# A change to a kernel

A Trainium2 kernel in Tile for eight cores. Each change is traced through the code before it is run; then its result is given, and at the end why.

## The inputs

From the reference program:

~~~python
D_MODEL = 1024
BATCH = 1
SEQ = 256
DEPTH = 2
POOL_WINDOWS = (2, 4, 8, 16)
N_POOL_GROUPS = 4
POOL_GROUP_DIM = 64
POOL_WIDTH = N_POOL_GROUPS * POOL_GROUP_DIM
DIFF_HEADS = 6
DIFF_HEAD_DIM = 64
DIFF_V_DIM = 2 * DIFF_HEAD_DIM
DIFF_QK = 2 * DIFF_HEADS * DIFF_HEAD_DIM
DIFF_WIDTH = DIFF_HEADS * DIFF_V_DIM
DIFF_QBLOCK = 128
CONV_CH = 256
CONV_WIDTH = 31
MOBA_HEADS = 6
MOBA_HEAD_DIM = 128
MOBA_WIDTH = MOBA_HEADS * MOBA_HEAD_DIM
MOBA_BLOCK = 256
MOBA_TOPK = 3
MOBA_QCHUNK = 16
MIX_WIDTH = POOL_WIDTH + DIFF_WIDTH
AB_IN = POOL_WIDTH + 2 * DIFF_QK + DIFF_WIDTH
CD_IN = 2 * CONV_CH + 3 * MOBA_WIDTH
D_FF = -(-8 * D_MODEL // (3 * 256)) * 256
N_AB = (DEPTH + 1) // 2
N_CD = DEPTH // 2
EPS = 1e-6
NEG = -1e30
kernel_name = "hybrid_pool_diffattn_conformer_moba_trunk"
_drawn_inputs = setup_float32
def setup_float32(seed: int = 0) -> dict:
    key = jax.random.key(0)
    ks = jax.random.split(key, 20)
    f32 = jnp.float32
    def nrm(k, shape, s):
        return jax.random.normal(k, shape, f32) * s
    return {
        "x": nrm(ks[0], (BATCH, SEQ, D_MODEL), 1.0),
        "norm_mix_g": 1.0 + nrm(ks[1], (DEPTH, D_MODEL), 0.02),
        "norm_ffn_g": 1.0 + nrm(ks[2], (DEPTH, D_MODEL), 0.02),
        "norm_final_g": 1.0 + nrm(ks[3], (D_MODEL,), 0.02),
        "ab_w_in": nrm(ks[4], (N_AB, D_MODEL, AB_IN), D_MODEL ** -0.5),
        "ab_w_out": nrm(ks[5], (N_AB, MIX_WIDTH, D_MODEL), MIX_WIDTH ** -0.5),
        "pool_w": nrm(ks[6], (N_AB, N_POOL_GROUPS, POOL_GROUP_DIM, POOL_GROUP_DIM), POOL_GROUP_DIM ** -0.5),
        "pool_scale": 1.0 + nrm(ks[7], (N_AB, POOL_WIDTH), 0.02),
        "diff_lambda": nrm(ks[8], (N_AB, 4, DIFF_HEAD_DIM), 0.1),
        "diff_subln_g": 1.0 + nrm(ks[9], (N_AB, DIFF_V_DIM), 0.02),
        "cd_w_in": nrm(ks[10], (N_CD, D_MODEL, CD_IN), D_MODEL ** -0.5),
        "cd_w_out": nrm(ks[11], (N_CD, MIX_WIDTH, D_MODEL), MIX_WIDTH ** -0.5),
        "conv_w": nrm(ks[12], (N_CD, CONV_WIDTH, CONV_CH), CONV_WIDTH ** -0.5),
        "conv_b": nrm(ks[13], (N_CD, CONV_CH), 0.02),
        "conv_ln_g": 1.0 + nrm(ks[14], (N_CD, CONV_CH), 0.02),
        "conv_ln_b": nrm(ks[15], (N_CD, CONV_CH), 0.02),
        "ffn_w_gate": nrm(ks[16], (DEPTH, D_MODEL, D_FF), D_MODEL ** -0.5),
        "ffn_w_up": nrm(ks[17], (DEPTH, D_MODEL, D_FF), D_MODEL ** -0.5),
        "ffn_w_down": nrm(ks[18], (DEPTH, D_FF, D_MODEL), D_FF ** -0.5),
    }
def setup_float32(seed=0):
    import zlib
    import numpy as np
    out = dict(_drawn_inputs(seed))
    spreads = {}
    factors = {'norm_ffn_g': 3.253,
     'norm_final_g': 3.013,
     'pool_scale': 7.182,
     'diff_subln_g': 3.933,
     'conv_b': 5.781,
     'conv_ln_g': 8.0,
     'conv_ln_b': 8.0}
    for name, (base, spread) in spreads.items():
        noise = np.random.default_rng([zlib.crc32(name.encode()), seed]).standard_normal(out[name].shape)
        drawn = base * np.exp(spread * noise) if base else spread * noise
        out[name] = __import__('jax').numpy.asarray(drawn.astype(out[name].dtype))
    for name, factor in factors.items():
        out[name] = (out[name] * factor).astype(out[name].dtype)
    return out
def setup_inputs():
    return {k: jnp.asarray(v).astype(jnp.bfloat16) for k, v in setup_float32(0).items()}
~~~

## The kernel

This version passes the check below.

~~~python
import numpy as np
import ml_dtypes
import concourse.bass as bass
from concourse import mybir
AF = mybir.ActivationFunctionType
ALU = mybir.AluOpType
AX = mybir.AxisListType
BF = mybir.dt.bfloat16
F32 = mybir.dt.float32
ALL = ("core_a", "core_b", "hbm")
EPS = 1e-6
WINDOWS = (2, 4, 8, 16)
def input_shard_spec():
    return {
        "ab_w_out": (None, None, ALL),
        "cd_w_out": (None, None, ALL),
        "ffn_w_gate": (None, None, ALL),
        "ffn_w_up": (None, None, ALL),
        "ffn_w_down": (None, ALL, None),
    }
def _bf(a):
    return np.ascontiguousarray(a.astype(ml_dtypes.bfloat16))
def _consts():
    i = np.arange(128)
    ident = np.eye(128, dtype=np.float32)
    mask = np.where(i[None, :] <= i[:, None], 0.0, -1e30).astype(np.float32)
    c1 = _bf(np.concatenate([ident, mask], axis=1))
    bands = []
    s, t = i[:, None], i[None, :]
    for w in WINDOWS:
        inside = ((t - s) >= 0) & ((t - s) < w)
        first = np.where(inside, 1.0 / np.minimum(t + 1, w), 0.0) - ident
        own = np.where(inside, 1.0 / w, 0.0) - ident
        prev = np.where((t + 128 - s) < w, 1.0 / w, 0.0)
        bands += [first, own, prev]
    cband = _bf(np.concatenate(bands, axis=1))
    wide = np.zeros((128, 15 * 128), np.float32)
    wide[:, 7 * 128:8 * 128] = ident
    sel = np.zeros((128, 8, 128), np.float32)
    for p in range(128):
        for c in range(8):
            sel[p, c, (p % 16) * 8 + c] = 1.0
    same = (i[:, None] // 8 == i[None, :] // 8).astype(np.float32)
    spread = (np.arange(8)[:, None] == (i[None, :] % 8)).astype(np.float32)
    return dict(c1=c1, cband=cband, wide=_bf(wide), sel=_bf(sel.reshape(128, 1024)),
                same=np.ascontiguousarray(same), spread=_bf(spread))
def kernel(tc, ins, outs):
    nc = tc.nc
    groups = [list(range(8))]
    pid = nc.partition_id()
    cst = {k: nc.inline_tensor(v, name="cst_" + k) for k, v in _consts().items()}
    x = ins["x"][0]
    out = outs[0][0]
    from contextlib import ExitStack
    with ExitStack() as es:
        pool = es.enter_context(tc.sbuf_pool(name="sbuf", bufs=1))
        wk = es.enter_context(tc.sbuf_pool(name="work", bufs=2))
        pa = es.enter_context(tc.psum_pool(name="pacc", bufs=4))
        pt = es.enter_context(tc.psum_pool(name="ptr", bufs=2))
        ps = es.enter_context(tc.psum_pool(name="pst", bufs=2))
        names = ["y0", "h0", "r0", "n0", "y1", "h1"]
        land = {(n, X): pool.tile([128, 8, 128], BF, name=f"l_{n}_{X}") for n in names for X in (0, 1)}
        for X in (0, 1):
            land["r1", X] = pool.tile([128, 1024], BF, name=f"l_r1_{X}")
            land["o", X] = pool.tile([128, 8, 128], BF, name=f"l_o_{X}")
        xt = [pool.tile([128, 1024], BF, name=f"x{X}") for X in (0, 1)]
        for X in (0, 1):
            nc.sync.dma_start(out=xt[X][:], in_=x[X * 128:(X + 1) * 128, :])
        keys = [(n, X) for n in names + ["r1", "o"] for X in (0, 1)]
        with tc.collective(replica_groups=groups, shared_outs=[land[k][:] for k in keys], sems=len(keys)) as cc:
            sem = dict(zip(keys, cc.sems))
            def prog(role):
                _role(nc, tc, cc, sem, land, pool, wk, pa, pt, ps, ins, cst, xt, x, out, pid, role)
            with tc.If(pid == 0) as c0:
                prog(0)
            with c0.Else():
                with tc.If(pid == 1) as c1:
                    prog(1)
                with c1.Else():
                    prog(2)
def _role(nc, tc, cc, sem, land, pool, wk, pa, pt, ps, ins, cst, xt, x, out, pid, role):
    attn = role == 2
    mm = nc.tensor.matmul
    act = nc.scalar.activation
    V = nc.vector
    nc.scalar.preload_act_table_set("natural_log_exp_and_others")
    def sb(shape, dtype, name):
        return pool.tile(shape, dtype, name=f"{name}")
    def tmp(shape, dtype, tag):
        return wk.tile(shape, dtype, name=tag)
    def acc(n=512):
        return pa.tile([128, n], F32, name="acc")
    def tr(n=1024):
        return pt.tile([128, n], BF, name="tr")
    def small(n=512):
        return ps.tile([128, n], F32, name="st")
    c1 = sb([128, 256], BF, "c1")
    nc.scalar.dma_start(out=c1[:], in_=cst["c1"][:, :])
    ident, mask = c1[:, 0:128], c1[:, 128:256]
    nv = 33 if attn else 103
    vr = sb([128, 128], BF, "vr")
    nc.scalar.dma_start(out=vr[0:16, :], in_=ins["norm_mix_g"][:, :].rearrange("a (k p) -> (a k) p", p=128))
    nc.scalar.dma_start(out=vr[16:32, :], in_=ins["norm_ffn_g"][:, :].rearrange("a (k p) -> (a k) p", p=128))
    nc.scalar.dma_start(out=vr[32:33, :], in_=ins["diff_subln_g"][:, :])
    if not attn:
        for r0, n in ((33, "pool_scale"), (35, "conv_b"), (37, "conv_ln_g"), (39, "conv_ln_b")):
            nc.scalar.dma_start(out=vr[r0:r0 + 2, :], in_=ins[n][:, :].rearrange("a (k p) -> (a k) p", p=128))
        nc.scalar.dma_start(out=vr[41:103, :], in_=ins["conv_w"][0].rearrange("a (k p) -> (a k) p", p=128))
    def wload(eng, name, src, k=8):
        f = src.shape[1]
        t = sb([128, k, f], BF, name)
        eng.dma_start(out=t[:], in_=src.rearrange("(k p) f -> p k f", p=128))
        return t
    w0, w1 = ins["ab_w_in"][0], ins["cd_w_in"][0]
    if attn:
        win0 = sb([128, 8, 384], BF, "win0")
        for j, base in enumerate((256 - 256, 256 + 768 - 256, 256 + 1536 - 256)):
            nc.sync.dma_start(
                out=win0[:, :, j * 128:(j + 1) * 128],
                in_=w0[:, bass.ds(pid * 128 + base, 128)].rearrange("(k p) f -> p k f", p=128))
    else:
        win0 = wload(nc.sync, "win0", w0[:, role * 128:(role + 1) * 128])
    xc = sb([128, 2, 128], BF, "xc")
    xcol = x[:, bass.ds(pid * 128, 128)] if attn else x[:, role * 128:(role + 1) * 128]
    nc.sync.dma_start(out=xc[:], in_=xcol.rearrange("(k p) f -> p k f", p=128))
    if attn:
        lam_r = sb([128, 256], BF, "lam_r")
        nc.scalar.dma_start(out=lam_r[:], in_=ins["diff_lambda"][:, :, :].rearrange("a b c -> a (b c)").partition_broadcast(128)
                            if False else ins["diff_lambda"][0].flatten().partition_broadcast(128))
    else:
        bands = sb([128, 2, 3, 128], BF, "bands")
        nc.scalar.dma_start(out=bands[:], in_=cst["cband"][:, role * 768:(role + 1) * 768].rearrange("p (g k t) -> p g k t", g=2, k=3))
        pw = sb([128, 128], BF, "pw")
        nc.gpsimd.memset(pw[:], 0.0)
        for g in (0, 1):
            nc.scalar.dma_start(out=pw[g * 64:(g + 1) * 64, g * 64:(g + 1) * 64], in_=ins["pool_w"][0, 2 * role + g])
    wo0 = wload(nc.sync, "wo0", ins["ab_w_out"][0])
    wg, wu, wd = [None, None], [None, None], [None, None]
    def load_ffn(l):
        wg[l] = wload(nc.sync, f"wg{l}", ins["ffn_w_gate"][l])
        wu[l] = wload(nc.sync, f"wu{l}", ins["ffn_w_up"][l])
        d = ins["ffn_w_down"][l]
        t = sb([128, 3, 1024], BF, f"wd{l}")
        nc.sync.dma_start(out=t[:, 0:2, :], in_=d[0:256, :].rearrange("(k p) f -> p k f", p=128))
        nc.sync.dma_start(out=t[0:96, 2, :], in_=d[256:352, :])
        wd[l] = t
    load_ffn(0)
    if attn:
        win1 = sb([128, 8, 384], BF, "win1")
        for j, base in enumerate((512 - 256, 512 + 768 - 256, 512 + 1536 - 256)):
            nc.sync.dma_start(
                out=win1[:, :, j * 128:(j + 1) * 128],
                in_=w1[:, bass.ds(pid * 128 + base, 128)].rearrange("(k p) f -> p k f", p=128))
    else:
        win1 = wload(nc.sync, "win1", w1[:, 0:512])
    wo1 = wload(nc.sync, "wo1", ins["cd_w_out"][0])
    load_ffn(1)
    er = sb([128, 1024], BF, "er")
    wide = cst["wide"]
    nc.sync.dma_start(out=er[:], in_=wide[:, bass.ds(896 - pid * 128, 1024)] if attn else wide[:, 896 - role * 128:1920 - role * 128])
    sel = sb([128, 8, 128], BF, "sel")
    nc.sync.dma_start(out=sel[:], in_=cst["sel"][:, :].rearrange("p (c m) -> p c m", c=8))
    same = sb([128, 128], F32, "same")
    nc.sync.dma_start(out=same[:], in_=cst["same"][:, :])
    spread = sb([8, 128], BF, "spread")
    nc.sync.dma_start(out=spread[:], in_=cst["spread"][:, :])
    g8 = sb([8, 128], BF, "g8")
    nc.sync.dma_start(out=g8[:], in_=ins["norm_final_g"][:].rearrange("(c f) -> c f", f=128))
    ones = sb([128, 128], BF, "ones")
    V.memset(ones[:], 1.0)
    eps = sb([128, 1], F32, "eps")
    V.memset(eps[:], EPS)
    vp = tr()
    nc.tensor.transpose(vp[:, 0:nv], vr[0:nv, :], ident[0:nv, 0:nv])
    vec = sb([128, 104], F32, "vec")
    V.tensor_copy(vec[:, 0:nv], vp[:, 0:nv])
    if attn:
        gsub = sb([128, 1], F32, "gsub")
        V.tensor_scalar(gsub[:], vec[:, 32:33], 0.8, None, op0=ALU.mult)
        lp = sb([128, 2, 64], F32, "lp")
        lr = lam_r[:].rearrange("p (a b c) -> p a b c", a=2, b=2)
        V.tensor_tensor(lp[:], lr[:, :, 0, :], lr[:, :, 1, :], op=ALU.mult)
        ls = sb([128, 2], F32, "ls")
        V.tensor_reduce(ls[:], lp[:], axis=AX.X, op=ALU.add)
        le = sb([128, 2], F32, "le")
        act(le[:], ls[:], AF.Exp)
        nlam = sb([128, 1], F32, "nlam")
        V.scalar_tensor_tensor(nlam[:], le[:, 1:2], -0.2, le[:, 0:1], op0=ALU.add, op1=ALU.subtract)
    def fold(eng, w, col):
        for k in range(8):
            eng.tensor_scalar(w[:, k, :], w[:, k, :], vec[:, col + k:col + k + 1], None, op0=ALU.mult)
    h = [sb([128, 128], F32, f"h{X}") for X in (0, 1)]
    xcp = tr()
    for X in (0, 1):
        nc.tensor.transpose(xcp[:, X * 128:(X + 1) * 128], xc[:, X, :], ident)
    for X in (0, 1):
        V.tensor_copy(h[X][:], xcp[:, X * 128:(X + 1) * 128])
    def send(key, src, **pat):
        inc = cc.remote_dma_broadcast_einops(land[key][:], src, remote_sem=sem[key], **pat)
        cc.wait_inc(sem[key], inc, acquire=[land[key][:]])
    def gather(n, X, src):
        send((n, X), src, repeat="R p f -> S p R f")
    def token_stats(src, want):
        sq = tmp([128, 8, 128], BF, "sq")
        act(sq[:, 0:3, :], src[:, 0:3, :], AF.Square)
        V.tensor_tensor(sq[:, 3:8, :], src[:, 3:8, :], src[:, 3:8, :], op=ALU.mult)
        ss = small()
        for k in range(8):
            mm(ss[:, 0:1], sq[:, k, :], ones[:, 0:1], start=(k == 0), stop=(k == 7))
        return stats_from(ss[:, 0:1], 1.0 / 1024, want)
    def stats_from(ss, scale, want):
        L = tmp([128, 1], F32, "L")
        act(L[:], ss, AF.Ln, bias=eps[:], scale=scale)
        res = []
        for e in want:
            r = tmp([128, 1], F32, f"r{abs(int(e * 2))}")
            act(r[:], L[:], AF.Exp, scale=e)
            res.append(r)
        return res
    kT, vS = [None, None], [None, None]
    qz = [None, None]
    if attn:
        for X in (0, 1):
            qz[X] = sb([128, 2, 128], BF, f"qz{X}")
            V.memset(qz[X][:], 0.0)
    def qkv(X, src, win, rstd, qscale, l):
        p = acc()
        for k in range(8):
            mm(p[:, 0:384], src[:, k, :], win[:, k, :], start=(k == 0), stop=(k == 7))
        q = tmp([128, 256], BF, "qk")
        V.tensor_scalar(q[:], p[:, 0:256], rstd[:], None, op0=ALU.mult)
        v = sb([128, 128], BF, f"v{l}{X}")
        act(v[:], p[:, 256:384], AF.Copy, scale=rstd[:])
        t = tr()
        for j in (0, 1):
            nc.tensor.transpose(t[:, j * 128:(j + 1) * 128], q[:, j * 128:(j + 1) * 128], ident)
        qT = sb([128, 128], BF, f"qT{l}{X}")
        k_ = sb([128, 128], BF, f"kT{l}{X}")
        V.tensor_copy(k_[:], t[:, 128:256])
        kT[X], vS[X] = k_, v
        if l == 1:
            act(qT[:], t[:, 0:128], AF.Copy, scale=qscale)
            return [qT[:]]
        for u in (0, 1):
            rows = slice(u * 64, (u + 1) * 64)
            act(qz[X][rows, u, :], t[rows, 0:128], AF.Copy, scale=qscale)
        return [qz[X][:, u, :] for u in (0, 1)]
    def softmax(X, qT, subs):
        nk = 128 * (X + 1)
        s = acc()
        sv = s[:, 0:subs * nk].rearrange("p (s k) -> p s k", s=subs)
        for u in range(subs):
            for kt in range(X + 1):
                o = sv[:, u, kt * 128:(kt + 1) * 128]
                mm(o, qT[u], kT[kt][:], start=True, stop=(kt != X))
                if kt == X:
                    mm(o, ident, mask, start=False, stop=True)
        nm = tmp([128, subs], F32, f"nm{subs}")
        V.tensor_reduce(nm[:], sv, axis=AX.X, op=ALU.max, negate=True)
        P = tmp([128, subs, nk], BF, f"P{subs}{X}")
        sm = tmp([128, subs], F32, f"sm{subs}")
        for u in range(subs):
            act(P[:, u, :], sv[:, u, :], AF.Exp, bias=nm[:, u:u + 1], accum_out=sm[:, u:u + 1])
        ri = tmp([128, subs], F32, f"ri{subs}")
        V.reciprocal(ri[:], sm[:])
        return P, ri
    def transposed(a, n, tag):
        t = tr()
        for j in range(n):
            nc.tensor.transpose(t[:, j * 128:(j + 1) * 128], a[:, j * 128:(j + 1) * 128], ident)
        o = tmp([128, n, 128], BF, tag)
        V.tensor_copy(o[:].rearrange("p a b -> p (a b)"), t[:, 0:n * 128])
        return o
    xT = [None, None]
    def l0_pre(X):
        sq = tmp([128, 1024], BF, "xsq")
        ss = tmp([128, 1], F32, "xss")
        act(sq[:], xt[X][:], AF.Square, accum_out=ss[:])
        (r,) = stats_from(ss[:], 1.0 / 1024, [-0.5])
        t = tr()
        for k in range(8):
            nc.tensor.transpose(t[:, k * 128:(k + 1) * 128], xt[X][:, k * 128:(k + 1) * 128], ident)
        xT[X] = sb([128, 8, 128], BF, f"xT{X}")
        V.tensor_tensor(xT[X][:], t[:].rearrange("p (k t) -> p k t", k=8),
                        vec[:, 0:8].unsqueeze(2).to_broadcast([128, 8, 128]), op=ALU.mult)
        return r
    def l0_attn(X):
        r = l0_pre(X)
        qT = qkv(X, xT[X], win0, r, 0.125, 0)
        P, ri = softmax(X, qT, 2)
        nk = 128 * (X + 1)
        r1 = tmp([128, 1], F32, "r1n")
        V.tensor_tensor(r1[:], ri[:, 1:2], nlam[:], op=ALU.mult)
        t1 = tmp([128, nk], BF, f"t1{X}")
        V.tensor_scalar(t1[:], P[:, 1, :], r1[:], None, op0=ALU.mult)
        a = tmp([128, nk], BF, f"a{X}")
        V.scalar_tensor_tensor(a[:], P[:, 0, :], ri[:, 0:1], t1[:], op0=ALU.mult, op1=ALU.add)
        aT = transposed(a, X + 1, f"aT{X}")
        o = small()
        for kt in range(X + 1):
            mm(o[:, 0:128], aT[:, kt, :], vS[kt][:], start=(kt == 0), stop=(kt == X))
        sq = tmp([128, 128], BF, "osq")
        ss = tmp([128, 1], F32, "oss")
        act(sq[:], o[:, 0:128], AF.Square, accum_out=ss[:])
        (rr,) = stats_from(ss[:], 1.0 / 128, [-0.5])
        y = tmp([128, 128], BF, "y")
        V.tensor_scalar(y[:], o[:, 0:128], rr[:], None, op0=ALU.mult)
        t = tr()
        nc.tensor.transpose(t[:, 0:128], y[:], ident)
        yT = sb([128, 128], BF, f"yT0{X}")
        V.tensor_scalar(yT[:], t[:, 0:128], gsub[:], None, op0=ALU.mult)
        gather("y0", X, yT[:])
    uS = [None, None]
    def l0_pool(X):
        r = l0_pre(X)
        p = acc()
        for k in range(8):
            mm(p[:, 0:128], xT[X][:, k, :], win0[:, k, :], start=(k == 0), stop=(k == 7))
        u = sb([128, 128], BF, f"u{X}")
        V.tensor_scalar(u[:], p[:, 0:128], r[:], None, op0=ALU.mult)
        uS[X] = u
        dT = small()
        for g in (0, 1):
            cols = slice(g * 64, (g + 1) * 64)
            if X == 0:
                mm(dT[cols, 0:128], uS[0][:, cols], bands[:, g, 0, :], start=True, stop=True)
            else:
                mm(dT[cols, 0:128], uS[0][:, cols], bands[:, g, 2, :], start=True, stop=False)
                mm(dT[cols, 0:128], uS[1][:, cols], bands[:, g, 1, :], start=False, stop=True)
        d = tmp([128, 128], BF, "dT")
        V.tensor_copy(d[:], dT[:, 0:128])
        yp = small()
        mm(yp[:, 0:128], pw[:], d[:], start=True, stop=True)
        yT = sb([128, 128], BF, f"yT0{X}")
        sc = vec[:, 33 + role:34 + role]
        V.tensor_scalar(yT[:], yp[:, 0:128], sc, None, op0=ALU.mult)
        gather("y0", X, yT[:])
    hb = {}
    def out_proj(X, l):
        Y = land[f"y{l}", X]
        p = small()
        w = wo0 if l == 0 else wo1
        for k in range(8):
            if l == 1 and k < 2:
                rhs = Y[:, 0:2, k * 64:(k + 1) * 64]
                o = p[:, 0:128].rearrange("p (a b) -> p a b", a=2)
            else:
                rhs, o = Y[:, k, :], p[:, 0:128]
            mm(o, w[:, k, :], rhs, start=(k == 0), stop=(k == 7))
        hn = sb([128, 128], BF, f"hb{l}{X}")
        V.tensor_tensor(hn[:], p[:, 0:128], h[X][:], op=ALU.add)
        hb[l, X] = hn
        gather(f"h{l}", X, hn[:])
        if l == 0:
            V.tensor_tensor(h[X][:], p[:, 0:128], h[X][:], op=ALU.add)
    def silu_parts(out_, g, nr, r2, u, n, tagp):
        e = tmp([128, n], F32, tagp + "e")
        act(e[:], g, AF.Exp, scale=nr[:])
        gs = tmp([128, n], F32, tagp + "gs")
        V.tensor_scalar(gs[:], g, r2[:], None, op0=ALU.mult)
        gu = tmp([128, n], F32, tagp + "gu")
        V.tensor_tensor(gu[:], u, gs[:], op=ALU.mult)
        div(out_, gu[:], e[:], tagp, n)
    def div(out_, num, e, tagp, n):
        e1 = tmp([128, n], F32, tagp + "e1")
        V.tensor_scalar(e1[:], e, 1.0, None, op0=ALU.add)
        rc = tmp([128, n], F32, tagp + "rc")
        V.reciprocal(rc[:], e1[:])
        V.tensor_tensor(out_, num, rc[:], op=ALU.mult)
    def ffn(X, l):
        H = land[f"h{l}", X]
        r, r2 = token_stats(H, [-0.5, -1.0])
        nr = tmp([128, 1], F32, "nr")
        V.tensor_scalar(nr[:], r[:], -1.0, None, op0=ALU.mult)
        g, u = acc(), acc()
        for k in range(8):
            mm(g[:, 0:352], H[:, k, :], wg[l][:, k, :], start=(k == 0), stop=(k == 7))
        for k in range(8):
            mm(u[:, 0:352], H[:, k, :], wu[l][:, k, :], start=(k == 0), stop=(k == 7))
        a = tmp([128, 352], BF, "fa")
        silu_parts(a[:], g[:, 0:352], nr, r2, u[:, 0:352], 352, "f")
        t = tr()
        for j in (0, 1):
            nc.tensor.transpose(t[:, j * 128:(j + 1) * 128], a[:, j * 128:(j + 1) * 128], ident)
        nc.tensor.transpose(t[0:96, 256:384], a[:, 256:352], ident)
        aT = tmp([128, 3, 128], BF, "faT")
        V.tensor_copy(aT[:, 0:2, :].rearrange("p a b -> p (a b)"), t[:, 0:256])
        V.tensor_copy(aT[0:96, 2, :], t[0:96, 256:384])
        kk = [128, 128, 96]
        part = sb([128, 8, 128], BF, f"part{l}{X}")
        if l == 0:
            for half in (0, 1):
                p = acc()
                for dt in range(4):
                    c = (half * 4 + dt) * 128
                    for j in range(3):
                        mm(p[:, dt * 128:(dt + 1) * 128], wd[l][0:kk[j], j, c:c + 128], aT[0:kk[j], j, :],
                           start=(j == 0), stop=(j == 2))
                dst = part[:, half * 4:half * 4 + 4, :].rearrange("p a b -> p (a b)")
                if half == 0:
                    act(dst, p[:], AF.Copy)
                else:
                    V.tensor_copy(dst, p[:])
            send(("r0", X), part[:], rearrange="R p S f -> S p R f")
        else:
            pf = part[:].rearrange("p a b -> p (a b)")
            for half in (0, 1):
                p = acc()
                c = slice(half * 512, half * 512 + 512)
                mm(p[:], hb[1, X][:], er[:, c], start=True, stop=False)
                for j in range(3):
                    mm(p[:], aT[0:kk[j], j, :], wd[l][0:kk[j], j, c], start=False, stop=(j == 2))
                if half == 0:
                    act(pf[:, c], p[:], AF.Copy)
                else:
                    V.tensor_copy(pf[:, c], p[:])
            send(("r1", X), pf, rearrange="R (S t) f -> S (R t) f")
    def reduce0(X):
        R = land["r0", X]
        p = small()
        for k in range(8):
            mm(p[:, 0:128], ident, R[:, k, :], start=(k == 0), stop=(k == 7))
        hn = sb([128, 128], BF, f"hn{X}")
        V.tensor_tensor(hn[:], p[:, 0:128], h[X][:], op=ALU.add)
        gather("n0", X, hn[:])
        V.tensor_tensor(h[X][:], p[:, 0:128], h[X][:], op=ALU.add)
    def l1_attn(X):
        H = land["n0", X]
        (r,) = token_stats(H, [-0.5])
        qT = qkv(X, H, win1, r, 128 ** -0.5, 1)
        P, ri = softmax(X, qT, 1)
        nk = 128 * (X + 1)
        a = tmp([128, nk], BF, f"a{X}")
        V.tensor_scalar(a[:], P[:, 0, :], ri[:], None, op0=ALU.mult)
        aT = transposed(a, X + 1, f"aT{X}")
        o = small()
        for kt in range(X + 1):
            mm(o[:, 0:128], vS[kt][:], aT[:, kt, :], start=(kt == 0), stop=(kt == X))
        yT = sb([128, 128], BF, f"yT1{X}")
        V.tensor_copy(yT[:], o[:, 0:128])
        gather("y1", X, yT[:])
    def l1_conv(X):
        t0 = X * 128 + role * 64
        lo = max(t0 - 30, 0)
        n, pad = t0 + 64 - lo, 30 - (t0 - lo)
        segs = []
        pos = lo
        while pos < t0 + 64:
            hx = pos // 128
            end = min((hx + 1) * 128, t0 + 64)
            segs.append((hx, pos - hx * 128, end - pos, pos - lo))
            pos = end
        sq = tmp([128, 8, 94], BF, "csq")
        ss = small()
        pr = [acc(), acc()]
        for hx, s, m, o in segs:
            H = land["n0", hx]
            V.tensor_tensor(sq[:, :, o:o + m], H[:, :, s:s + m], H[:, :, s:s + m], op=ALU.mult)
            for k in range(8):
                mm(ss[:, o:o + m], ones[:], sq[:, k, o:o + m], start=(k == 0), stop=(k == 7))
            for c in range(4):
                for k in range(8):
                    mm(pr[c // 2][:, (c % 2) * 94 + o:(c % 2) * 94 + o + m], win1[:, k, c * 128:(c + 1) * 128],
                       H[:, k, s:s + m], start=(k == 0), stop=(k == 7))
        L = tmp([128, 94], F32, "cL")
        act(L[:, 0:n], ss[:, 0:n], AF.Ln, bias=eps[:], scale=1.0 / 1024)
        R = tmp([128, 94], F32, "cR")
        act(R[:, 0:n], L[:, 0:n], AF.Exp, scale=-0.5)
        Rb = R[:, 0:n].unsqueeze(1).to_broadcast([128, 2, n])
        uv = pr[0][:, 0:188].rearrange("p (c t) -> p c t", c=2)[:, :, 0:n]
        bv = pr[1][:, 0:188].rearrange("p (c t) -> p c t", c=2)[:, :, 0:n]
        br = tmp([128, 2, 94], F32, "cbr")
        V.tensor_tensor(br[:, :, 0:n], bv, Rb, op=ALU.mult)
        e = tmp([128, 2, 94], F32, "ce")
        act(e[:, :, 0:n], br[:, :, 0:n], AF.Exp, scale=-1.0)
        ur = tmp([128, 2, 94], F32, "cur")
        V.tensor_tensor(ur[:, :, 0:n], uv, Rb, op=ALU.mult)
        e1 = tmp([128, 2, 94], F32, "ce1")
        V.tensor_scalar(e1[:, :, 0:n], e[:, :, 0:n], 1.0, None, op0=ALU.add)
        rc = tmp([128, 2, 94], F32, "crc")
        V.reciprocal(rc[:, :, 0:n], e1[:, :, 0:n])
        hg = tmp([128, 2, 94], BF, "chg")
        if pad:
            V.memset(hg[:, :, 0:pad], 0.0)
        V.tensor_tensor(hg[:, :, pad:94], ur[:, :, 0:n], rc[:, :, 0:n], op=ALU.mult)
        cp = acc()
        for c in (0, 1):
            for j in range(31):
                mm(cp[:, c * 64:(c + 1) * 64], diag[:, j, c, :], hg[:, c, j:j + 64], start=(j == 0), stop=(j == 30))
        cf = tmp([128, 2, 64], F32, "cf")
        cb = tmp([128, 2, 64], BF, "cb")
        for c in (0, 1):
            act(cf[:, c, :], cp[:, c * 64:(c + 1) * 64], AF.Identity, bias=vec[:, 35 + c:36 + c])
            V.tensor_scalar(cb[:, c, :], cp[:, c * 64:(c + 1) * 64], vec[:, 35 + c:36 + c], None, op0=ALU.add)
        mu = small()
        for c in (0, 1):
            mm(mu[:, 0:64], on256[:], cb[:, c, :], start=(c == 0), stop=(c == 1))
        d = tmp([128, 2, 64], F32, "cd")
        V.tensor_tensor(d[:], cf[:], mu[:, 0:64].unsqueeze(1).to_broadcast([128, 2, 64]), op=ALU.subtract)
        dq = tmp([128, 2, 64], BF, "cdq")
        act(dq[:], d[:], AF.Square)
        va = small()
        for c in (0, 1):
            mm(va[:, 0:64], on256[:], dq[:, c, :], start=(c == 0), stop=(c == 1))
        L2 = tmp([128, 64], F32, "cL2")
        act(L2[:], va[:, 0:64], AF.Ln, bias=eps[:])
        rs = tmp([128, 64], F32, "crs")
        act(rs[:], L2[:], AF.Exp, scale=-0.5)
        z = tmp([128, 2, 64], F32, "cz")
        V.tensor_tensor(z[:], d[:], rs[:].unsqueeze(1).to_broadcast([128, 2, 64]), op=ALU.mult)
        zz = tmp([128, 2, 64], F32, "czz")
        for c in (0, 1):
            V.tensor_scalar(zz[:, c, :], z[:, c, :], vec[:, 37 + c:38 + c], vec[:, 39 + c:40 + c], op0=ALU.mult, op1=ALU.add)
        ez = tmp([128, 2, 64], F32, "cez")
        act(ez[:], zz[:], AF.Exp, scale=-1.0)
        yT = sb([128, 128], BF, f"yT1{X}")
        fl = lambda t: t[:].rearrange("p a b -> p (a b)")
        div(yT[:], fl(zz), fl(ez), "cz", 128)
        gather("y1", X, yT[:])
    def final(X):
        R = land["r1", X]
        p = small()
        for c in range(8):
            mm(p[:, 0:128], sel[:, c, :], R[:, c * 128:(c + 1) * 128], start=(c == 0), stop=(c == 7))
        sq = tmp([128, 128], F32, "zsq")
        ss = tmp([128, 1], F32, "zss")
        act(sq[:], p[:, 0:128], AF.Square, accum_out=ss[:])
        tot = small()
        mm(tot[:, 0:1], same[:], ss[:], start=True, stop=True)
        (r,) = stats_from(tot[:, 0:1], 1.0 / 1024, [-0.5])
        o = sb([128, 128], BF, f"o{X}")
        V.scalar_tensor_tensor(o[:], p[:, 0:128], r[:], gf[:], op0=ALU.mult, op1=ALU.mult)
        gather("o", X, o[:])
        if role == 0:
            dst = out[X * 128:(X + 1) * 128, :].rearrange("(R t) (c f) -> (t c) R f", R=8, f=128) if False else \
                out[X * 128:(X + 1) * 128, :].flatten().rearrange("(R p f) -> p R f", R=8, p=128)
            nc.sync.dma_start(out=dst, in_=land["o", X][:])
    mixer0 = l0_attn if attn else l0_pool
    mixer1 = l1_attn if attn else l1_conv
    mixer0(0)
    mixer0(1)
    fold(nc.gpsimd, wg[0], 16)
    fold(V, wu[0], 16)
    out_proj(0, 0)
    out_proj(1, 0)
    if not attn:
        diag = sb([128, 31, 2, 128], BF, "diag")
        for j in range(31):
            for c in (0, 1):
                V.tensor_scalar(diag[:, j, c, :], ident, vec[:, 41 + 2 * j + c:42 + 2 * j + c], None, op0=ALU.mult)
        on256 = sb([128, 128], BF, "on256")
        V.memset(on256[:], 1.0 / 256)
    ffn(0, 0)
    fold(V, win1, 8)
    fold(nc.gpsimd, wg[1], 24)
    fold(nc.gpsimd, wu[1], 24)
    ffn(1, 0)
    gp = small()
    mm(gp[:, 0:128], spread[:], g8[:], start=True, stop=True)
    gf = sb([128, 128], F32, "gf")
    V.tensor_copy(gf[:], gp[:, 0:128])
    reduce0(0)
    reduce0(1)
    mixer1(0)
    mixer1(1)
    out_proj(0, 1)
    out_proj(1, 1)
    ffn(0, 1)
    ffn(1, 1)
    final(0)
    final(1)
~~~

## The check

Each version is built for the chip and then run in the instruction-level simulator with its race detector on. The run must end, and the outputs must be finite and agree with the reference within bounds. A version can fail by a data race, a semaphore race, a deadlock, NaN or inf, wrong values, a read of memory that it has not written, or a refusal by the build. The simulator fills memory that was never written with NaN and refuses most reads of bytes that still belong to an earlier tile. Tile gives a tile its slot at its first write; tiles of one tag take their slots in the order in which the code first writes them, while other ready work may be reordered; a deadlock over slots is found when the kernel is built.

## Change 1, to the kernel above

~~~diff
--- before.py
+++ after.py
@@ -66,7 +66,10 @@
         xt = [pool.tile([128, 1024], BF, name=f"x{X}") for X in (0, 1)]
         for X in (0, 1):
             nc.sync.dma_start(out=xt[X][:], in_=x[X * 128:(X + 1) * 128, :])
-        keys = [(n, X) for n in names + ["r1", "o"] for X in (0, 1)]
+        for n in ("h0", "n0", "h1"):
+            for X in (0, 1):
+                land[n + "s", X] = pool.tile([128, 8, 1], F32, name=f"l_{n}s_{X}")
+        keys = list(land)
         with tc.collective(replica_groups=groups, shared_outs=[land[k][:] for k in keys], sems=len(keys)) as cc:
             sem = dict(zip(keys, cc.sems))
             def prog(role):
@@ -83,7 +86,7 @@
     mm = nc.tensor.matmul
     act = nc.scalar.activation
     V = nc.vector
-    nc.scalar.preload_act_table_set("natural_log_exp_and_others")
+    nc.scalar.preload_act_table_set("exp_and_others")
     def sb(shape, dtype, name):
         return pool.tile(shape, dtype, name=f"{name}")
     def tmp(shape, dtype, tag):
@@ -97,27 +100,36 @@
     c1 = sb([128, 256], BF, "c1")
     nc.scalar.dma_start(out=c1[:], in_=cst["c1"][:, :])
     ident, mask = c1[:, 0:128], c1[:, 128:256]
-    nv = 33 if attn else 103
+    nv = 12 if attn else 82
     vr = sb([128, 128], BF, "vr")
-    nc.scalar.dma_start(out=vr[0:16, :], in_=ins["norm_mix_g"][:, :].rearrange("a (k p) -> (a k) p", p=128))
-    nc.scalar.dma_start(out=vr[16:32, :], in_=ins["norm_ffn_g"][:, :].rearrange("a (k p) -> (a k) p", p=128))
-    nc.scalar.dma_start(out=vr[32:33, :], in_=ins["diff_subln_g"][:, :])
+    def own(src):
+        return src[:, bass.ds(pid * 128, 128)] if attn else src[:, role * 128:(role + 1) * 128]
+    nc.scalar.dma_start(out=vr[0:8, :], in_=ins["norm_mix_g"][0].rearrange("(k p) -> k p", p=128))
+    nc.scalar.dma_start(out=vr[8:9, :], in_=own(ins["norm_ffn_g"][0:1, :]))
+    nc.scalar.dma_start(out=vr[9:10, :], in_=own(ins["norm_mix_g"][1:2, :]))
+    nc.scalar.dma_start(out=vr[10:11, :], in_=own(ins["norm_ffn_g"][1:2, :]))
+    nc.scalar.dma_start(out=vr[11:12, :], in_=ins["diff_subln_g"][:, :])
     if not attn:
-        for r0, n in ((33, "pool_scale"), (35, "conv_b"), (37, "conv_ln_g"), (39, "conv_ln_b")):
+        for r0, n in ((12, "pool_scale"), (14, "conv_b"), (16, "conv_ln_g"), (18, "conv_ln_b")):
             nc.scalar.dma_start(out=vr[r0:r0 + 2, :], in_=ins[n][:, :].rearrange("a (k p) -> (a k) p", p=128))
-        nc.scalar.dma_start(out=vr[41:103, :], in_=ins["conv_w"][0].rearrange("a (k p) -> (a k) p", p=128))
+        nc.scalar.dma_start(out=vr[20:82, :], in_=ins["conv_w"][0].rearrange("a (k p) -> (a k) p", p=128))
     def wload(eng, name, src, k=8):
         f = src.shape[1]
         t = sb([128, k, f], BF, name)
-        eng.dma_start(out=t[:], in_=src.rearrange("(k p) f -> p k f", p=128))
+        for k0 in range(0, k, 4):
+            eng.dma_start(out=t[:, k0:k0 + 4, :], in_=src[k0 * 128:(k0 + 4) * 128, :].rearrange("(k p) f -> p k f", p=128))
         return t
     w0, w1 = ins["ab_w_in"][0], ins["cd_w_in"][0]
+    def load_qkv(name, w, base):
+        t = sb([128, 8, 384], BF, name)
+        v = w[:, base:base + 2304].rearrange("(k p) (j c) -> p k j c", p=128, j=3)
+        for k in range(0, 8, 2):
+            for j in range(3):
+                nc.sync.dma_start(out=t[:, k:k + 2, j * 128:(j + 1) * 128],
+                                  in_=w[k * 128:(k + 2) * 128, bass.ds(pid * 128 + (base + j * 768 - 256), 128)].rearrange("(k p) f -> p k f", p=128))
+        return t
     if attn:
-        win0 = sb([128, 8, 384], BF, "win0")
-        for j, base in enumerate((256 - 256, 256 + 768 - 256, 256 + 1536 - 256)):
-            nc.sync.dma_start(
-                out=win0[:, :, j * 128:(j + 1) * 128],
-                in_=w0[:, bass.ds(pid * 128 + base, 128)].rearrange("(k p) f -> p k f", p=128))
+        win0 = load_qkv("win0", w0, 256)
     else:
         win0 = wload(nc.sync, "win0", w0[:, role * 128:(role + 1) * 128])
     xc = sb([128, 2, 128], BF, "xc")
@@ -141,16 +153,13 @@
         wu[l] = wload(nc.sync, f"wu{l}", ins["ffn_w_up"][l])
         d = ins["ffn_w_down"][l]
         t = sb([128, 3, 1024], BF, f"wd{l}")
-        nc.sync.dma_start(out=t[:, 0:2, :], in_=d[0:256, :].rearrange("(k p) f -> p k f", p=128))
+        for k0 in (0, 1):
+            nc.sync.dma_start(out=t[:, k0, :], in_=d[k0 * 128:(k0 + 1) * 128, :])
         nc.sync.dma_start(out=t[0:96, 2, :], in_=d[256:352, :])
         wd[l] = t
     load_ffn(0)
     if attn:
-        win1 = sb([128, 8, 384], BF, "win1")
-        for j, base in enumerate((512 - 256, 512 + 768 - 256, 512 + 1536 - 256)):
-            nc.sync.dma_start(
-                out=win1[:, :, j * 128:(j + 1) * 128],
-                in_=w1[:, bass.ds(pid * 128 + base, 128)].rearrange("(k p) f -> p k f", p=128))
+        win1 = load_qkv("win1", w1, 512)
     else:
         win1 = wload(nc.sync, "win1", w1[:, 0:512])
     wo1 = wload(nc.sync, "wo1", ins["cd_w_out"][0])
@@ -168,15 +177,13 @@
     nc.sync.dma_start(out=g8[:], in_=ins["norm_final_g"][:].rearrange("(c f) -> c f", f=128))
     ones = sb([128, 128], BF, "ones")
     V.memset(ones[:], 1.0)
-    eps = sb([128, 1], F32, "eps")
-    V.memset(eps[:], EPS)
     vp = tr()
     nc.tensor.transpose(vp[:, 0:nv], vr[0:nv, :], ident[0:nv, 0:nv])
-    vec = sb([128, 104], F32, "vec")
+    vec = sb([128, 84], F32, "vec")
     V.tensor_copy(vec[:, 0:nv], vp[:, 0:nv])
     if attn:
         gsub = sb([128, 1], F32, "gsub")
-        V.tensor_scalar(gsub[:], vec[:, 32:33], 0.8, None, op0=ALU.mult)
+        V.tensor_scalar(gsub[:], vec[:, 11:12], 0.8, None, op0=ALU.mult)
         lp = sb([128, 2, 64], F32, "lp")
         lr = lam_r[:].rearrange("p (a b c) -> p a b c", a=2, b=2)
         V.tensor_tensor(lp[:], lr[:, :, 0, :], lr[:, :, 1, :], op=ALU.mult)
@@ -186,9 +193,6 @@
         act(le[:], ls[:], AF.Exp)
         nlam = sb([128, 1], F32, "nlam")
         V.scalar_tensor_tensor(nlam[:], le[:, 1:2], -0.2, le[:, 0:1], op0=ALU.add, op1=ALU.subtract)
-    def fold(eng, w, col):
-        for k in range(8):
-            eng.tensor_scalar(w[:, k, :], w[:, k, :], vec[:, col + k:col + k + 1], None, op0=ALU.mult)
     h = [sb([128, 128], F32, f"h{X}") for X in (0, 1)]
     xcp = tr()
     for X in (0, 1):
@@ -200,23 +204,37 @@
         cc.wait_inc(sem[key], inc, acquire=[land[key][:]])
     def gather(n, X, src):
         send((n, X), src, repeat="R p f -> S p R f")
-    def token_stats(src, want):
-        sq = tmp([128, 8, 128], BF, "sq")
-        act(sq[:, 0:3, :], src[:, 0:3, :], AF.Square)
-        V.tensor_tensor(sq[:, 3:8, :], src[:, 3:8, :], src[:, 3:8, :], op=ALU.mult)
+    mhalf = sb([128, 1], F32, "mhalf")
+    V.memset(mhalf[:], -0.5)
+    def rsqrt(ss, scale, tag):
+        m = tmp([128, 1], F32, tag + "m")
+        V.tensor_scalar(m[:], ss, scale, EPS, op0=ALU.mult, op1=ALU.add)
+        r = tmp([128, 1], F32, tag + "r")
+        nc.gpsimd.tensor_tensor(r[:], m[:], mhalf[:], op=ALU.pow)
+        return r
+    hgp = {}
+    def prescale(X, col):
+        t = sb([128, 128], F32, f"hgp{col}{X}")
+        V.tensor_scalar(t[:], h[X][:], vec[:, col:col + 1], None, op0=ALU.mult)
+        hgp[X] = t
+    def publish(n, X, p, col):
+        hn = sb([128, 128], F32, f"h_{n}{X}")
+        V.tensor_tensor(hn[:], p, h[X][:], op=ALU.add)
+        hg = sb([128, 128], BF, f"hg_{n}{X}")
+        V.scalar_tensor_tensor(hg[:], p, vec[:, col:col + 1], hgp[X][:], op0=ALU.mult, op1=ALU.add)
+        gather(n, X, hg[:])
+        sq = tmp([128, 128], BF, "sq")
+        act(sq[:], hn[:], AF.Square)
         ss = small()
-        for k in range(8):
-            mm(ss[:, 0:1], sq[:, k, :], ones[:, 0:1], start=(k == 0), stop=(k == 7))
-        return stats_from(ss[:, 0:1], 1.0 / 1024, want)
-    def stats_from(ss, scale, want):
-        L = tmp([128, 1], F32, "L")
-        act(L[:], ss, AF.Ln, bias=eps[:], scale=scale)
-        res = []
-        for e in want:
-            r = tmp([128, 1], F32, f"r{abs(int(e * 2))}")
-            act(r[:], L[:], AF.Exp, scale=e)
-            res.append(r)
-        return res
+        mm(ss[:, 0:1], sq[:], ones[:, 0:1], start=True, stop=True)
+        st = sb([128, 1], F32, f"st_{n}{X}")
+        V.tensor_copy(st[:], ss[:, 0:1])
+        gather(n + "s", X, st[:])
+        h[X] = hn
+    def token_rstd(n, X):
+        ss = tmp([128, 1], F32, "tss")
+        V.tensor_reduce(ss[:], land[n + "s", X][:].rearrange("p r b -> p (r b)"), axis=AX.X, op=ALU.add)
+        return rsqrt(ss[:], 1.0 / 1024, "t")
     kT, vS = [None, None], [None, None]
     qz = [None, None]
     if attn:
@@ -276,7 +294,7 @@
         sq = tmp([128, 1024], BF, "xsq")
         ss = tmp([128, 1], F32, "xss")
         act(sq[:], xt[X][:], AF.Square, accum_out=ss[:])
-        (r,) = stats_from(ss[:], 1.0 / 1024, [-0.5])
+        r = rsqrt(ss[:], 1.0 / 1024, "x")
         t = tr()
         for k in range(8):
             nc.tensor.transpose(t[:, k * 128:(k + 1) * 128], xt[X][:, k * 128:(k + 1) * 128], ident)
@@ -302,7 +320,7 @@
         sq = tmp([128, 128], BF, "osq")
         ss = tmp([128, 1], F32, "oss")
         act(sq[:], o[:, 0:128], AF.Square, accum_out=ss[:])
-        (rr,) = stats_from(ss[:], 1.0 / 128, [-0.5])
+        rr = rsqrt(ss[:], 1.0 / 128, "o")
         y = tmp([128, 128], BF, "y")
         V.tensor_scalar(y[:], o[:, 0:128], rr[:], None, op0=ALU.mult)
         t = tr()
@@ -332,7 +350,7 @@
         yp = small()
         mm(yp[:, 0:128], pw[:], d[:], start=True, stop=True)
         yT = sb([128, 128], BF, f"yT0{X}")
-        sc = vec[:, 33 + role:34 + role]
+        sc = vec[:, 12 + role:13 + role]
         V.tensor_scalar(yT[:], yp[:, 0:128], sc, None, op0=ALU.mult)
         gather("y0", X, yT[:])
     hb = {}
@@ -347,38 +365,32 @@
             else:
                 rhs, o = Y[:, k, :], p[:, 0:128]
             mm(o, w[:, k, :], rhs, start=(k == 0), stop=(k == 7))
-        hn = sb([128, 128], BF, f"hb{l}{X}")
-        V.tensor_tensor(hn[:], p[:, 0:128], h[X][:], op=ALU.add)
-        hb[l, X] = hn
-        gather(f"h{l}", X, hn[:])
+        publish(f"h{l}", X, p[:, 0:128], 8 if l == 0 else 10)
         if l == 0:
-            V.tensor_tensor(h[X][:], p[:, 0:128], h[X][:], op=ALU.add)
-    def silu_parts(out_, g, nr, r2, u, n, tagp):
-        e = tmp([128, n], F32, tagp + "e")
-        act(e[:], g, AF.Exp, scale=nr[:])
-        gs = tmp([128, n], F32, tagp + "gs")
-        V.tensor_scalar(gs[:], g, r2[:], None, op0=ALU.mult)
-        gu = tmp([128, n], F32, tagp + "gu")
-        V.tensor_tensor(gu[:], u, gs[:], op=ALU.mult)
-        div(out_, gu[:], e[:], tagp, n)
-    def div(out_, num, e, tagp, n):
-        e1 = tmp([128, n], F32, tagp + "e1")
-        V.tensor_scalar(e1[:], e, 1.0, None, op0=ALU.add)
-        rc = tmp([128, n], F32, tagp + "rc")
-        V.reciprocal(rc[:], e1[:])
-        V.tensor_tensor(out_, num, rc[:], op=ALU.mult)
+            prescale(X, 9)
+        else:
+            hb[X] = sb([128, 128], BF, f"hb{X}")
+            act(hb[X][:], h[X][:], AF.Copy)
     def ffn(X, l):
         H = land[f"h{l}", X]
-        r, r2 = token_stats(H, [-0.5, -1.0])
-        nr = tmp([128, 1], F32, "nr")
-        V.tensor_scalar(nr[:], r[:], -1.0, None, op0=ALU.mult)
+        r = token_rstd(f"h{l}", X)
+        rh = tmp([128, 1], F32, "rh")
+        V.tensor_scalar(rh[:], r[:], 0.5, None, op0=ALU.mult)
+        r2 = tmp([128, 1], F32, "r2")
+        V.tensor_tensor(r2[:], r[:], rh[:], op=ALU.mult)
         g, u = acc(), acc()
         for k in range(8):
             mm(g[:, 0:352], H[:, k, :], wg[l][:, k, :], start=(k == 0), stop=(k == 7))
         for k in range(8):
             mm(u[:, 0:352], H[:, k, :], wu[l][:, k, :], start=(k == 0), stop=(k == 7))
         a = tmp([128, 352], BF, "fa")
-        silu_parts(a[:], g[:, 0:352], nr, r2, u[:, 0:352], 352, "f")
+        th = tmp([128, 352], BF, "fth")
+        act(th[:], g[:, 0:352], AF.Tanh, scale=rh[:])
+        gs = tmp([128, 352], BF, "fgs")
+        V.tensor_scalar(gs[:], g[:, 0:352], r2[:], None, op0=ALU.mult)
+        w = tmp([128, 352], BF, "fw")
+        V.scalar_tensor_tensor(w[:], th[:], 1.0, gs[:], op0=ALU.add, op1=ALU.mult)
+        V.tensor_tensor(a[:], u[:, 0:352], w[:], op=ALU.mult)
         t = tr()
         for j in (0, 1):
             nc.tensor.transpose(t[:, j * 128:(j + 1) * 128], a[:, j * 128:(j + 1) * 128], ident)
@@ -407,7 +419,7 @@
             for half in (0, 1):
                 p = acc()
                 c = slice(half * 512, half * 512 + 512)
-                mm(p[:], hb[1, X][:], er[:, c], start=True, stop=False)
+                mm(p[:], hb[X][:], er[:, c], start=True, stop=False)
                 for j in range(3):
                     mm(p[:], aT[0:kk[j], j, :], wd[l][0:kk[j], j, c], start=False, stop=(j == 2))
                 if half == 0:
@@ -420,13 +432,11 @@
         p = small()
         for k in range(8):
             mm(p[:, 0:128], ident, R[:, k, :], start=(k == 0), stop=(k == 7))
-        hn = sb([128, 128], BF, f"hn{X}")
-        V.tensor_tensor(hn[:], p[:, 0:128], h[X][:], op=ALU.add)
-        gather("n0", X, hn[:])
-        V.tensor_tensor(h[X][:], p[:, 0:128], h[X][:], op=ALU.add)
+        publish("n0", X, p[:, 0:128], 9)
+        prescale(X, 10)
     def l1_attn(X):
         H = land["n0", X]
-        (r,) = token_stats(H, [-0.5])
+        r = token_rstd("n0", X)
         qT = qkv(X, H, win1, r, 128 ** -0.5, 1)
         P, ri = softmax(X, qT, 1)
         nk = 128 * (X + 1)
@@ -450,72 +460,69 @@
             end = min((hx + 1) * 128, t0 + 64)
             segs.append((hx, pos - hx * 128, end - pos, pos - lo))
             pos = end
-        sq = tmp([128, 8, 94], BF, "csq")
-        ss = small()
         pr = [acc(), acc()]
         for hx, s, m, o in segs:
             H = land["n0", hx]
-            V.tensor_tensor(sq[:, :, o:o + m], H[:, :, s:s + m], H[:, :, s:s + m], op=ALU.mult)
-            for k in range(8):
-                mm(ss[:, o:o + m], ones[:], sq[:, k, o:o + m], start=(k == 0), stop=(k == 7))
-            for c in range(4):
+            for c in (2, 3, 0, 1):
                 for k in range(8):
                     mm(pr[c // 2][:, (c % 2) * 94 + o:(c % 2) * 94 + o + m], win1[:, k, c * 128:(c + 1) * 128],
                        H[:, k, s:s + m], start=(k == 0), stop=(k == 7))
-        L = tmp([128, 94], F32, "cL")
-        act(L[:, 0:n], ss[:, 0:n], AF.Ln, bias=eps[:], scale=1.0 / 1024)
-        R = tmp([128, 94], F32, "cR")
-        act(R[:, 0:n], L[:, 0:n], AF.Exp, scale=-0.5)
-        Rb = R[:, 0:n].unsqueeze(1).to_broadcast([128, 2, n])
+        r = token_rstd("n0", X)
+        dr = tmp([128, 128], F32, "cdr")
+        V.tensor_scalar(dr[:], ident, r[:], None, op0=ALU.mult)
+        rp = small()
+        mm(rp[:, 0:128], onesf[:], dr[:], start=True, stop=True)
+        act(Rall[:, X * 128:(X + 1) * 128], rp[:, 0:128], AF.Copy)
+        Rb = Rall[:, lo:lo + n].unsqueeze(1).to_broadcast([128, 2, n])
         uv = pr[0][:, 0:188].rearrange("p (c t) -> p c t", c=2)[:, :, 0:n]
         bv = pr[1][:, 0:188].rearrange("p (c t) -> p c t", c=2)[:, :, 0:n]
         br = tmp([128, 2, 94], F32, "cbr")
         V.tensor_tensor(br[:, :, 0:n], bv, Rb, op=ALU.mult)
         e = tmp([128, 2, 94], F32, "ce")
-        act(e[:, :, 0:n], br[:, :, 0:n], AF.Exp, scale=-1.0)
+        act(e[:, :, 0:n], br[:, :, 0:n], AF.Tanh, scale=0.5)
         ur = tmp([128, 2, 94], F32, "cur")
         V.tensor_tensor(ur[:, :, 0:n], uv, Rb, op=ALU.mult)
-        e1 = tmp([128, 2, 94], F32, "ce1")
-        V.tensor_scalar(e1[:, :, 0:n], e[:, :, 0:n], 1.0, None, op0=ALU.add)
-        rc = tmp([128, 2, 94], F32, "crc")
-        V.reciprocal(rc[:, :, 0:n], e1[:, :, 0:n])
         hg = tmp([128, 2, 94], BF, "chg")
         if pad:
             V.memset(hg[:, :, 0:pad], 0.0)
-        V.tensor_tensor(hg[:, :, pad:94], ur[:, :, 0:n], rc[:, :, 0:n], op=ALU.mult)
+        for c in (0, 1):
+            V.scalar_tensor_tensor(hg[:, c, pad:94], e[:, c, 0:n], 1.0, ur[:, c, 0:n], op0=ALU.add, op1=ALU.mult)
         cp = acc()
         for c in (0, 1):
             for j in range(31):
                 mm(cp[:, c * 64:(c + 1) * 64], diag[:, j, c, :], hg[:, c, j:j + 64], start=(j == 0), stop=(j == 30))
-        cf = tmp([128, 2, 64], F32, "cf")
         cb = tmp([128, 2, 64], BF, "cb")
+        act(cb[:, 0, :], cp[:, 0:64], AF.Identity, bias=vec[:, 14:15])
+        V.tensor_scalar(cb[:, 1, :], cp[:, 64:128], vec[:, 15:16], None, op0=ALU.add)
+        dp = acc()
         for c in (0, 1):
-            act(cf[:, c, :], cp[:, c * 64:(c + 1) * 64], AF.Identity, bias=vec[:, 35 + c:36 + c])
-            V.tensor_scalar(cb[:, c, :], cp[:, c * 64:(c + 1) * 64], vec[:, 35 + c:36 + c], None, op0=ALU.add)
-        mu = small()
-        for c in (0, 1):
-            mm(mu[:, 0:64], on256[:], cb[:, c, :], start=(c == 0), stop=(c == 1))
-        d = tmp([128, 2, 64], F32, "cd")
-        V.tensor_tensor(d[:], cf[:], mu[:, 0:64].unsqueeze(1).to_broadcast([128, 2, 64]), op=ALU.subtract)
+            for c2 in (c, 1 - c):
+                mm(dp[:, c * 64:(c + 1) * 64], centre[:, 0 if c2 == c else 1, :], cb[:, c2, :], start=(c2 == c), stop=(c2 != c))
         dq = tmp([128, 2, 64], BF, "cdq")
-        act(dq[:], d[:], AF.Square)
+        act(dq[:].rearrange("p a b -> p (a b)"), dp[:, 0:128], AF.Square)
         va = small()
         for c in (0, 1):
-            mm(va[:, 0:64], on256[:], dq[:, c, :], start=(c == 0), stop=(c == 1))
-        L2 = tmp([128, 64], F32, "cL2")
-        act(L2[:], va[:, 0:64], AF.Ln, bias=eps[:])
-        rs = tmp([128, 64], F32, "crs")
-        act(rs[:], L2[:], AF.Exp, scale=-0.5)
+            mm(va[0:64, 0:1], dq[:, c, :], ones[:, 0:1], start=(c == 0), stop=(c == 1))
+        vm = tmp([64, 1], F32, "cvm")
+        V.tensor_scalar(vm[:], va[0:64, 0:1], 1.0 / 256, EPS, op0=ALU.mult, op1=ALU.add)
+        rs = tmp([64, 1], F32, "crs")
+        nc.gpsimd.tensor_tensor(rs[:], vm[:], mhalf[0:64, :], op=ALU.pow)
+        ds = tmp([64, 64], F32, "cds")
+        V.tensor_scalar(ds[:], ident[0:64, 0:64], rs[:], None, op0=ALU.mult)
+        rb = small()
+        mm(rb[:, 0:64], onesf[0:64, :], ds[:], start=True, stop=True)
+        rbs = tmp([128, 64], F32, "crbs")
+        act(rbs[:], rb[:, 0:64], AF.Copy)
         z = tmp([128, 2, 64], F32, "cz")
-        V.tensor_tensor(z[:], d[:], rs[:].unsqueeze(1).to_broadcast([128, 2, 64]), op=ALU.mult)
-        zz = tmp([128, 2, 64], F32, "czz")
+        V.tensor_tensor(z[:], dp[:, 0:128].rearrange("p (c t) -> p c t", c=2), rbs[:].unsqueeze(1).to_broadcast([128, 2, 64]), op=ALU.mult)
+        zh = tmp([128, 2, 64], F32, "czh")
         for c in (0, 1):
-            V.tensor_scalar(zz[:, c, :], z[:, c, :], vec[:, 37 + c:38 + c], vec[:, 39 + c:40 + c], op0=ALU.mult, op1=ALU.add)
-        ez = tmp([128, 2, 64], F32, "cez")
-        act(ez[:], zz[:], AF.Exp, scale=-1.0)
+            V.tensor_scalar(zh[:, c, :], z[:, c, :], lnh[:, c:c + 1], lnh[:, 2 + c:3 + c], op0=ALU.mult, op1=ALU.add)
+        tz = tmp([128, 2, 64], F32, "ctz")
+        act(tz[:], zh[:], AF.Tanh)
         yT = sb([128, 128], BF, f"yT1{X}")
         fl = lambda t: t[:].rearrange("p a b -> p (a b)")
-        div(yT[:], fl(zz), fl(ez), "cz", 128)
+        V.scalar_tensor_tensor(yT[:], fl(tz), 1.0, fl(zh), op0=ALU.add, op1=ALU.mult)
         gather("y1", X, yT[:])
     def final(X):
         R = land["r1", X]
@@ -527,7 +534,7 @@
         act(sq[:], p[:, 0:128], AF.Square, accum_out=ss[:])
         tot = small()
         mm(tot[:, 0:1], same[:], ss[:], start=True, stop=True)
-        (r,) = stats_from(tot[:, 0:1], 1.0 / 1024, [-0.5])
+        r = rsqrt(tot[:, 0:1], 1.0 / 1024, "z")
         o = sb([128, 128], BF, f"o{X}")
         V.scalar_tensor_tensor(o[:], p[:, 0:128], r[:], gf[:], op0=ALU.mult, op1=ALU.mult)
         gather("o", X, o[:])
@@ -539,21 +546,26 @@
     mixer1 = l1_attn if attn else l1_conv
     mixer0(0)
     mixer0(1)
-    fold(nc.gpsimd, wg[0], 16)
-    fold(V, wu[0], 16)
+    prescale(0, 8)
+    prescale(1, 8)
     out_proj(0, 0)
     out_proj(1, 0)
     if not attn:
         diag = sb([128, 31, 2, 128], BF, "diag")
+        wh = sb([128, 62], F32, "wh")
+        V.tensor_scalar(wh[:], vec[:, 20:82], 0.5, None, op0=ALU.mult)
         for j in range(31):
             for c in (0, 1):
-                V.tensor_scalar(diag[:, j, c, :], ident, vec[:, 41 + 2 * j + c:42 + 2 * j + c], None, op0=ALU.mult)
-        on256 = sb([128, 128], BF, "on256")
-        V.memset(on256[:], 1.0 / 256)
+                V.tensor_scalar(diag[:, j, c, :], ident, wh[:, 2 * j + c:2 * j + c + 1], None, op0=ALU.mult)
+        centre = sb([128, 2, 128], BF, "centre")
+        V.memset(centre[:, 1, :], -1.0 / 256)
+        V.tensor_scalar(centre[:, 0, :], ident, -1.0 / 256, None, op0=ALU.add)
+        onesf = sb([128, 128], F32, "onesf")
+        V.memset(onesf[:], 1.0)
+        Rall = sb([128, 256], F32, "Rall")
+        lnh = sb([128, 4], F32, "lnh")
+        V.tensor_scalar(lnh[:], vec[:, 16:20], 0.5, None, op0=ALU.mult)
     ffn(0, 0)
-    fold(V, win1, 8)
-    fold(nc.gpsimd, wg[1], 24)
-    fold(nc.gpsimd, wu[1], 24)
     ffn(1, 0)
     gp = small()
     mm(gp[:, 0:128], spread[:], g8[:], start=True, stop=True)
~~~

### Trace

1. Inventory in diff order.
- `keys = list(land)`: six new F32 landing tiles `[128, 8, 1]`; semaphores go from 16 to 22.
- Preload set becomes `exp_and_others`.
- `vr`/`vec` rows renumbered: 12 (attention) or 82 (conv) rows, three through `own`.
- `wload`, `load_qkv` and the `wd` load are split into smaller DMAs.
- `eps`, `fold`, `token_stats`, `stats_from`, `silu_parts` and `div` are removed. `rsqrt` (GpSimd pow), `prescale`, `publish` and `token_rstd` are added.
- `out_proj`, `ffn`, `reduce0` and `l1_attn` use them; sigmoid becomes tanh.
- `l1_conv`: new norm through `Rall`, `onesf`, `centre`, `lnh`, and tanh gates.
- Tail: folds removed, `prescale(X, 8)` and the new constants added.

2. Row numbering. Rows 0–7 take `norm_mix_g[0]` as 8×128. Rows 8, 9 and 10 take one core's 128 channels, and row 11 the 128 subln values. Conv cores add 12–13, 14–15, 16–17, 18–19 and 62 rows at 20–81. So `nv` is 12 or 82 and every row below it is written before the transpose. Readers match: `vec[:, 11:12]` subln, `12 + role` pool scale, `14:15`/`15:16` bias, `16:20` norm pair, `20:82` taps. `vec` has 84 columns, and nothing reads past 81.

3. Split loads. `wload` runs k0 = 0 and 4, covering k 0–7. `load_qkv` covers k pairs 0, 2, 4, 6 and j 0–2. Its column start is `pid * 128 + (base + j * 768 - 256)`: for pid 2, base 256, j 0 it is 256; for pid 7, j 2 it is 896+1536 = 2432, ending at 2560, which is `AB_IN`. With base 512 the last end is 2816, which is `CD_IN`. The view `v` is never used. `wd` rows 0–127, 128–255 and 256–351 are all still loaded.

4. Are removed names still called? `stats_from` had callers in `token_stats`, `l0_pre`, `l0_attn` and `final`; all now use `rsqrt` or `token_rstd`. `div` had callers in `silu_parts` and conv, both gone. `eps` and `on256` have no remaining reader. No `AF.Ln` remains. The Trainium skill's ScalarE activation page lists exp and tanh together in `exp_and_others`, with the cheap functions as filler in every set, so one set serves Exp, Tanh, Copy, Identity and Square.

5. Operands of `rsqrt`. The PSUM or SBUF sum is read by VectorE into F32 `m`. GpSimd then reads only SBUF `m` and `mhalf`, which is what the skill's rule that GpSimd cannot reach PSUM requires. `mhalf` is memset before the first call in `mixer0(0)`. The inputs are sums of squares plus 1e-6, so the power is finite. Whether pow is offered by this GpSimd instruction the Trainium skill does not say; nothing printed rejects it.

6. `publish` arithmetic. `hgp[X]` is h·g with channels on partitions, and `hg = p·g + h·g`, so the landing tile already carries the gain the folds used to supply. Columns: h0 uses 8 after `prescale(X, 8)`; then `prescale(X, 9)` on the new h serves `publish("n0", …, 9)`; `prescale(X, 10)` serves h1. Each prescale precedes its reader, and `hgp{col}{X}` names are distinct. `h[X] = hn` replaces the old in-place add, and `hb[X]` copies the ungained h1 for the `er` residual.

7. Statistics. `mm(ss[:, 0:1], sq[:], ones[:, 0:1])` gives [tokens, 1], the sum over 128 channels. Each core sends a 4-byte column into slot R of `[128, 8, 1]`, and `token_rstd` sums the eight F32 values and scales by 1/1024. The first reader sits behind `cc.wait_inc(... acquire=[land[key][:]])` for the stats key itself. Does `ffn` wait for both keys? H comes under key h, the sum under hs, and each send has its own wait. Sources `hg_…` and `st_…` are uniquely named in the one-buffer pool, so no later write hits an outgoing transfer.

8. Could these sends and waits form a cycle between cores? The `n` send needs only p and hgp; the `ns` send needs only this core's hn. A wait on `n` is met by sends that all cores issue before needing `n`, and likewise for `ns`. Every role calls the same sequence y0, h0, r0, n0, y1, h1, r1, o. GpSimd pows placed behind a wait depend on nothing later, so no ring appears.

9. PSUM slots. Tag `st` has 2: `p` and then `ss` inside `publish` occupy both. `p` frees after hn and hg, `ss` after the copy to `st`; neither needs a third tile. In conv, `rp`, `va` and `rb` are evacuated one after another. Tag `acc` has 4: `pr[1]`, `pr[0]`, `cp`, `dp`. With the loop `(2, 3, 0, 1)` `pr[1]` takes its slot first, but for X=1 both `pr` tiles can take the slots freed by X=0's `br` and `ur`, which precede `cp`. No cycle.

10. `Rall` bounds. Role 0: X=0 has lo 0, n 64, writes 0:128, reads 0:64. X=1 has lo 98, n 94, reads 98:192, where 98:128 came from X=0 and the rest from X=1. Role 1: reads 34:128, then 162:256. Every byte is written earlier. `onesf`ᵀ times diag(r) puts r[token] on all partitions; both operands are F32.

11. Gates. FFN: rh = r/2, r2 = r²/2; (tanh(rh·g)+1)·g·r²/2·u equals silu(rg)·ru. Conv: (1+tanh(b/2))·u is twice the gated value, and `wh` halves the taps. Output: zh = zz/2, and (1+tanh(zh))·zh is silu(zz). For X=0, role 0, pad is 30 and `hg[:, c, pad:94]` takes 64 columns, equal to n.

12. Layer norm. `centre` holds 255/256 on the diagonal and −1/256 elsewhere, all exact in bf16. For c=1 the order is c2 = 1, then 0, start on the first, stop on the second. Does c=1's start harm c=0's columns? The skill's PSUM page says start clears bits over the bank, not data, and c=0's group has already stopped. `va[0:64, 0:1]` is written on exactly the 64 partitions read. `rs` is [64, 1]; `onesf[0:64, :]` with `ds` [64, 64] yields [128, 64], all read columns written. `z` reads one PSUM operand, `dp`, plus SBUF `rbs`. Rounding conv to bf16 before centring costs about 2⁻⁹ relative, comparable with other bf16 steps here.

13. Constants and space. `centre`, `onesf`, `Rall` and `lnh` are made before `mixer1`. F32 additions of a few KiB are outweighed by dropped FFN temporaries: five F32 352-wide tags at two buffers (14,080 bytes) become three bf16 ones (4,224), and `sq` and `csq` shrink or vanish.

14. Weighing: no fault followed from the printed lines. The riskiest new access is the stats landing tile, closed by the `cc.wait_inc` on its own semaphore; next is `Rall` across X, closed by `mixer1(0)` preceding `mixer1(1)`. Residual risk lies in GpSimd pow, the 4-byte broadcast and extra bf16 rounding. The forecast is that the version passes.

Verdict before the run: it passes the check (chance of passing: 80 in 100).

### Result

The version passed the check.

## Why change 1 passed

A near version produced NaN or inf:

~~~text
concourse.bass_interp.WorkerFailure: Worker process crashed during simulation: 4 (exit code 1), 6 (exit code 1)
Worker 4 raised bass_rust.NonfiniteError: st_h00_2481 has 1 nan elements, 0.390625%
(The other workers' errors are in this exception's `raised`, and on stderr.)
~~~

From that version to this one:

~~~diff
--- before.py
+++ after.py
@@ -69,5 +69,5 @@
         for n in ("h0", "n0", "h1"):
             for X in (0, 1):
-                land[n + "s", X] = pool.tile([128, 8, 2], BF, name=f"l_{n}s_{X}")
+                land[n + "s", X] = pool.tile([128, 8, 1], F32, name=f"l_{n}s_{X}")
         keys = list(land)
         with tc.collective(replica_groups=groups, shared_outs=[land[k][:] for k in keys], sems=len(keys)) as cc:
@@ -178,6 +178,4 @@
     ones = sb([128, 128], BF, "ones")
     V.memset(ones[:], 1.0)
-    eps = sb([128, 1], F32, "eps")
-    V.memset(eps[:], EPS)
     vp = tr()
     nc.tensor.transpose(vp[:, 0:nv], vr[0:nv, :], ident[0:nv, 0:nv])
@@ -232,9 +230,9 @@
         st = sb([128, 1], F32, f"st_{n}{X}")
         V.tensor_copy(st[:], ss[:, 0:1])
-        gather(n + "s", X, st[:].bitcast(BF))
+        gather(n + "s", X, st[:])
         h[X] = hn
     def token_rstd(n, X):
         ss = tmp([128, 1], F32, "tss")
-        V.tensor_reduce(ss[:], land[n + "s", X][:].rearrange("p r b -> p (r b)").bitcast(F32), axis=AX.X, op=ALU.add)
+        V.tensor_reduce(ss[:], land[n + "s", X][:].rearrange("p r b -> p (r b)"), axis=AX.X, op=ALU.add)
         return rsqrt(ss[:], 1.0 / 1024, "t")
     kT, vS = [None, None], [None, None]
~~~

The place most easily broken is the dtype of the new statistics exchange. `publish` sums squares into `st`, F32 `[128, 1]`, and sends it with `gather(n + "s", X, st[:])` into `pool.tile([128, 8, 1], F32, ...)`. Every element is therefore a finite sum.

The near version sent the same bytes as `st[:].bitcast(BF)` into `[128, 8, 2]` BF and cast back only inside `token_rstd`. Its message fits that view: `st_h00` is `st_{n}{X}` with n = "h0", X = 0, and 1 NaN at 0.390625% means 256 elements, which is 128 × 2 halves; the F32 tile has 128.

A finite F32 always has a finite-looking upper half, because that half holds its exponent. The lower half is mantissa bits only, and all ones in the eight exponent positions with a nonzero remainder read as a bf16 NaN. The same sums went through as F32 in the version that passed, so they are finite and the failing element is a lower half. About one random 16-bit pattern in 256 matches, so only some workers trip; worker 4's error is printed, worker 6's is not.

The rule that decides the case is read from the message's element count: the simulator refuses non-finite elements in the dtype an operand is accessed as. The bytes themselves were sound, so a plain copy on a chip would probably carry them intact (not run). The dropped `eps` tile had no reader here.

The trace in hindsight. The forecast was right. Step 7 decided most of it: a 4-byte column per core, summed as "the eight F32 values", each key with its own wait. It did not name what the F32 type guards against, a mantissa half read as a bf16 NaN; step 14 put the risk of that tile on its wait and, without a mechanism, on "the 4-byte broadcast". Recounted and agreeing: 22 semaphores, column ends 2560 and 2816, 14,080 and 4,224 bytes, the `Rall` ranges 98:192, 34:128 and 162:256. The run settles, for the simulator only, the doubts left in step 14: GpSimd pow, the 4-byte broadcast and the extra bf16 rounding. The chip was not run.

To carry over. When a change sends F32 values through a bf16 bitcast, check whether a lower half can form a bf16 NaN pattern, since the simulator judged finiteness by the dtype of the access; keep source and landing tile F32.
